# Reordering of the HGRN output normalisation across ScalarE and VectorE, ahead of the first output projection

A Trainium2 kernel in raw Bass, reviewed for correctness before it was run.

## The reference

~~~python
import math
import jax, jax.numpy as jnp
from jax import lax
import numpy as np
D_MODEL = 1024
BATCH = 1
SEQ = 256
DEPTH = 1
HG_HEADS = 4
HG_KDIM = 128
HG_VDIM = 128
HG_WIDTH = HG_HEADS * HG_KDIM
CHUNK = 32
LRU_WIDTH = 512
LRU_BLOCKS = 8
LRU_BLOCK_DIM = LRU_WIDTH // LRU_BLOCKS
CONV_WIDTH = 4
LRU_C = 8.0
D_MIX = HG_WIDTH + LRU_WIDTH
D_IN = 4 * HG_WIDTH + 2 * LRU_WIDTH
D_FF = -(-8 * D_MODEL // (3 * 256)) * 256
EPS = 1e-6
def rms_norm(x, w):
    xf = x.astype(jnp.float32)
    y = xf * lax.rsqrt(jnp.mean(xf * xf, axis=-1, keepdims=True) + EPS)
    return (y * w.astype(jnp.float32)).astype(x.dtype)
def hgrn2_mix(q, f_logit, i, g, lb, norm_w):
    B, S, _ = q.shape
    out_dtype = q.dtype
    qf = jax.nn.silu(q.astype(jnp.float32))
    f = lb + (1.0 - lb) * jax.nn.sigmoid(f_logit.astype(jnp.float32))
    log_f = jnp.log(f)
    k = 1.0 - f
    v = i.astype(jnp.float32)
    n_chunks = S // CHUNK
    def to_chunks(t, d):
        return t.reshape(B, n_chunks, CHUNK, HG_HEADS, d).transpose(1, 0, 3, 2, 4)
    qc, kc, gc, vc = to_chunks(qf, HG_KDIM), to_chunks(k, HG_KDIM), to_chunks(log_f, HG_KDIM), to_chunks(v, HG_VDIM)
    causal = jnp.tril(jnp.ones((CHUNK, CHUNK), dtype=bool))
    def step(state, xs):
        q_, k_, lg, v_ = xs
        b = jnp.cumsum(lg, axis=-2)
        b_last = b[..., -1:, :]
        q_dec = q_ * jnp.exp(b)
        k_dec = k_ * jnp.exp(-b)
        scores = jnp.where(causal, jnp.einsum('bhtk,bhsk->bhts', q_dec, k_dec), 0.0)
        o = jnp.einsum('bhts,bhsv->bhtv', scores, v_) + jnp.einsum('bhtk,bhkv->bhtv', q_dec, state)
        k_state = k_ * jnp.exp(b_last - b)
        new_state = jnp.exp(b_last)[..., 0, :, None] * state + jnp.einsum('bhsk,bhsv->bhkv', k_state, v_)
        return new_state, o
    state0 = jnp.zeros((B, HG_HEADS, HG_KDIM, HG_VDIM), jnp.float32)
    _, o = lax.scan(step, state0, (qc, kc, gc, vc))
    o = o.transpose(1, 0, 3, 2, 4).reshape(B, S, HG_HEADS, HG_VDIM)
    o = o * lax.rsqrt(jnp.mean(o * o, axis=-1, keepdims=True) + EPS) * norm_w.astype(jnp.float32)
    o = o * jax.nn.silu(g.astype(jnp.float32).reshape(B, S, HG_HEADS, HG_VDIM))
    return o.reshape(B, S, HG_WIDTH).astype(out_dtype)
def rglru_mix(xb, gate_b, conv_w, conv_b, wa, ba, wx, bx, a_param):
    B, S, W = xb.shape
    out_dtype = xb.dtype
    x_pad = jnp.pad(xb, ((0, 0), (CONV_WIDTH - 1, 0), (0, 0)))
    xc = conv_b + sum(x_pad[:, tap:tap + S] * conv_w[tap] for tap in range(CONV_WIDTH))
    xc = xc.astype(jnp.float32)
    xblk = xc.reshape(B, S, LRU_BLOCKS, LRU_BLOCK_DIM)
    r = jax.nn.sigmoid(jnp.einsum('bsnd,nde->bsne', xblk, wa.astype(jnp.float32)).reshape(B, S, W) + ba)
    ig = jax.nn.sigmoid(jnp.einsum('bsnd,nde->bsne', xblk, wx.astype(jnp.float32)).reshape(B, S, W) + bx)
    log_a = -LRU_C * r * jax.nn.softplus(-a_param.astype(jnp.float32))
    a = jnp.exp(log_a)
    b_in = jnp.sqrt(-jnp.expm1(2.0 * log_a)) * (ig * xc)
    def combine(lhs, rhs):
        a1, b1 = lhs
        a2, b2 = rhs
        return a1 * a2, a2 * b1 + b2
    _, h = lax.associative_scan(combine, (a, b_in), axis=1)
    y = h * jax.nn.gelu(gate_b.astype(jnp.float32), approximate=True)
    return y.astype(out_dtype)
def first_inputs(seed: int = 0) -> dict:
    key = jax.random.key(seed)
    ks = jax.random.split(key, 20)
    f32 = jnp.float32
    nrm = lambda k, shape, scale: (jax.random.normal(k, shape, f32) * scale)
    s_lru = jax.random.uniform(ks[12], (DEPTH, LRU_WIDTH), f32, 0.9, 0.999) ** (1.0 / LRU_C)
    return {
        'x': nrm(ks[0], (BATCH, SEQ, D_MODEL), 1.0),
        'mix_norm_w': 1.0 + nrm(ks[1], (DEPTH, D_MODEL), 0.02),
        'w_in': nrm(ks[2], (DEPTH, D_MODEL, D_IN), D_MODEL ** -0.5),
        'hg_lb': nrm(ks[3], (DEPTH + 1, HG_WIDTH), 0.5),
        'hg_norm_w': 1.0 + nrm(ks[4], (DEPTH, HG_VDIM), 0.02),
        'conv_w': nrm(ks[5], (DEPTH, CONV_WIDTH, LRU_WIDTH), CONV_WIDTH ** -0.5),
        'conv_b': nrm(ks[6], (DEPTH, LRU_WIDTH), 0.02),
        'lru_wa': nrm(ks[7], (DEPTH, LRU_BLOCKS, LRU_BLOCK_DIM, LRU_BLOCK_DIM), LRU_BLOCK_DIM ** -0.5),
        'lru_ba': nrm(ks[8], (DEPTH, LRU_WIDTH), 0.02),
        'lru_wx': nrm(ks[9], (DEPTH, LRU_BLOCKS, LRU_BLOCK_DIM, LRU_BLOCK_DIM), LRU_BLOCK_DIM ** -0.5),
        'lru_bx': nrm(ks[10], (DEPTH, LRU_WIDTH), 0.02),
        'lru_a': jnp.log(s_lru) - jnp.log1p(-s_lru),
        'w_out': nrm(ks[11], (DEPTH, D_MIX, D_MODEL), D_MIX ** -0.5),
        'ffn_norm_w': 1.0 + nrm(ks[13], (DEPTH, D_MODEL), 0.02),
        'w_gate_up': nrm(ks[14], (DEPTH, D_MODEL, 2 * D_FF), D_MODEL ** -0.5),
        'w_down': nrm(ks[15], (DEPTH, D_FF, D_MODEL), D_FF ** -0.5),
        'final_norm_w': 1.0 + nrm(ks[16], (D_MODEL,), 0.02),
    }
def first_block(x, mix_norm_w, w_in, hg_lb, hg_norm_w, conv_w, conv_b, lru_wa, lru_ba,
              lru_wx, lru_bx, lru_a, w_out, ffn_norm_w, w_gate_up, w_down, final_norm_w):
    lb_all = jnp.cumsum(jax.nn.softmax(hg_lb.astype(jnp.float32), axis=0), axis=0)
    h = x
    for l in range(DEPTH):
        xn = rms_norm(h, mix_norm_w[l])
        proj = jnp.einsum('bsd,de->bse', xn, w_in[l])
        q, f_logit, i_v, g, lru_x, lru_gate = jnp.split(
            proj, [HG_WIDTH, 2 * HG_WIDTH, 3 * HG_WIDTH, 4 * HG_WIDTH, 4 * HG_WIDTH + LRU_WIDTH], axis=-1)
        o_hg = hgrn2_mix(q, f_logit, i_v, g, lb_all[l], hg_norm_w[l])
        o_lru = rglru_mix(lru_x, lru_gate, conv_w[l], conv_b[l], lru_wa[l], lru_ba[l],
                          lru_wx[l], lru_bx[l], lru_a[l])
        mixed = jnp.concatenate([o_hg, o_lru], axis=-1)
        h = h + jnp.einsum('bse,ed->bsd', mixed, w_out[l])
        hn = rms_norm(h, ffn_norm_w[l])
        gate, up = jnp.split(jnp.einsum('bsd,df->bsf', hn, w_gate_up[l]), 2, axis=-1)
        h = h + jnp.einsum('bsf,fd->bsd', jax.nn.silu(gate) * up, w_down[l])
    return rms_norm(h, final_norm_w)
D_MIX_2 = D_MODEL
HEAD_DIM = 64
RET_WIDTH = D_MIX_2 // 2
SB_WIDTH = D_MIX_2 - RET_WIDTH
N_RET_HEADS = RET_WIDTH // HEAD_DIM
N_SB_HEADS = SB_WIDTH // HEAD_DIM
RET_CHUNK = 128
SB_BLOCK = 128
ROPE_BASE = 10000.0
IN_COLS = 4 * RET_WIDTH + 3 * SB_WIDTH
N_KEYS = 128
N_EXPERTS = N_KEYS * N_KEYS
PEER_HEADS = 8
PEER_TOPK = 16
PEER_QDIM = 256
PEER_HALF = PEER_QDIM // 2
PEER_BLOCK = 128
def rms_norm_2(x, gain):
    xf = x.astype(jnp.float32)
    y = xf * lax.rsqrt(jnp.mean(xf * xf, axis=-1, keepdims=True) + EPS)
    return (y * gain.astype(jnp.float32)).astype(x.dtype)
def rotary(x, positions):
    half = HEAD_DIM // 2
    inv_freq = ROPE_BASE ** (-jnp.arange(half, dtype=jnp.float32) / half)
    ang = positions.astype(jnp.float32)[..., None] * inv_freq
    cos = jnp.cos(ang)[:, :, None, :]
    sin = jnp.sin(ang)[:, :, None, :]
    x1 = x[..., :half].astype(jnp.float32)
    x2 = x[..., half:].astype(jnp.float32)
    out = jnp.concatenate([x1 * cos - x2 * sin, x2 * cos + x1 * sin], axis=-1)
    return out.astype(x.dtype)
def retention(q, k, v, positions):
    B, S, H, D = q.shape
    C = RET_CHUNK
    NC = S // C
    q = rotary(q, positions)
    k = rotary(k, positions) * (D ** -0.5)
    log_g = jnp.log1p(-(2.0 ** (-5.0 - jnp.arange(H, dtype=jnp.float32))))
    idx = jnp.arange(C, dtype=jnp.float32)
    rel = idx[:, None] - idx[None, :]
    decay_intra = jnp.where(rel >= 0, jnp.exp(log_g[:, None, None] * jnp.maximum(rel, 0.0)), 0.0)
    xi = jnp.exp(log_g[:, None] * (idx + 1.0))
    zeta = jnp.exp(log_g[:, None] * (C - 1.0 - idx))
    chunk_decay = jnp.exp(log_g * C)
    qc = q.reshape(B, NC, C, H, D)
    kc = k.reshape(B, NC, C, H, D)
    vc = v.reshape(B, NC, C, H, D)
    scores = jnp.einsum('bnihd,bnjhd->bnhij', qc, kc) * decay_intra
    y_intra = jnp.einsum('bnhij,bnjhd->bnihd', scores, vc)
    kv = jnp.einsum('bnjhd,hj,bnjhe->nbhde', kc, zeta, vc).astype(jnp.float32)
    def step(state, kv_i):
        return chunk_decay[None, :, None, None] * state + kv_i, state
    _, states = lax.scan(step, jnp.zeros((B, H, D, D), jnp.float32), kv)
    y_cross = jnp.einsum('bnihd,nbhde,hi->bnihe', qc, states, xi)
    return (y_intra + y_cross).reshape(B, S, H, D)
def head_group_norm(y, gain):
    B, S, H, D = y.shape
    yf = y.astype(jnp.float32)
    mu = jnp.mean(yf, axis=-1, keepdims=True)
    var = jnp.mean(jnp.square(yf - mu), axis=-1, keepdims=True)
    yn = (yf - mu) * lax.rsqrt(var + EPS)
    return yn.reshape(B, S, H * D) * gain.astype(jnp.float32)
def stick_breaking(q, k, v):
    B, S, H, D = q.shape
    NB = S // SB_BLOCK
    q_blocks = q.reshape(B, NB, SB_BLOCK, H, D).transpose(1, 0, 3, 2, 4)
    kt = k.transpose(0, 2, 1, 3)
    vt = v.transpose(0, 2, 1, 3)
    key_pos = jnp.arange(S)
    scale = D ** -0.5
    def block(args):
        qi, start = args
        z = jnp.einsum('bhqd,bhsd->bhqs', qi, kt).astype(jnp.float32) * scale
        q_pos = start + jnp.arange(SB_BLOCK)
        mask = key_pos[None, :] < q_pos[:, None]
        log_beta = jax.nn.log_sigmoid(z)
        log_stay = jnp.where(mask, log_beta - z, 0.0)
        log_w = log_beta + lax.cumsum(log_stay, axis=3, reverse=True) - log_stay
        w = jnp.where(mask, jnp.exp(log_w), 0.0)
        return jnp.einsum('bhqs,bhsd->bhqd', w.astype(vt.dtype), vt)
    starts = jnp.arange(NB) * SB_BLOCK
    out = lax.map(block, (q_blocks, starts))
    return out.transpose(1, 0, 3, 2, 4).reshape(B, S, H, D)
def peer(h, w_query, sub_keys, expert_down, expert_up):
    B, S, Dm = h.shape
    T = B * S
    K = PEER_TOPK
    ht = h.reshape(T, Dm)
    qry = (ht @ w_query).reshape(T, PEER_HEADS, 2, PEER_HALF)
    sub_scores = jnp.einsum('thpc,hpkc->thpk', qry, sub_keys).astype(jnp.float32)
    top_s, top_i = lax.top_k(sub_scores, K)
    cand_s = top_s[:, :, 0, :, None] + top_s[:, :, 1, None, :]
    cand_id = top_i[:, :, 0, :, None] * N_KEYS + top_i[:, :, 1, None, :]
    best_s, best_c = lax.top_k(cand_s.reshape(T, PEER_HEADS, K * K), K)
    expert_id = jnp.take_along_axis(cand_id.reshape(T, PEER_HEADS, K * K), best_c, axis=-1)
    gate = jax.nn.softmax(best_s, axis=-1)
    NBK = T // PEER_BLOCK
    ids = expert_id.reshape(NBK, PEER_BLOCK, PEER_HEADS * K)
    gates = gate.reshape(NBK, PEER_BLOCK, PEER_HEADS * K)
    xs = ht.reshape(NBK, PEER_BLOCK, Dm)
    def block(args):
        xb, ib, gb = args
        u = expert_down[ib]
        a = jnp.einsum('pd,ped->pe', xb, u).astype(jnp.float32)
        act = jax.nn.gelu(a, approximate=False) * gb
        v = expert_up[ib]
        return jnp.einsum('pe,ped->pd', act.astype(xb.dtype), v)
    y = lax.map(block, (xs, ids, gates))
    return y.reshape(B, S, Dm)
def second_inputs(seed: int = 0) -> dict:
    key = jax.random.key(seed)
    ks = jax.random.split(key, 16)
    f32 = jnp.float32
    nrm = lambda k, shape, s: jax.random.normal(k, shape, f32) * s
    return {
        "x": nrm(ks[0], (BATCH, SEQ, D_MODEL), 1.0),
        "c": nrm(ks[1], (BATCH, D_MODEL), 1.0),
        "positions": jnp.broadcast_to(jnp.arange(SEQ, dtype=jnp.int32)[None, :], (BATCH, SEQ)),
        "ada_w": nrm(ks[2], (DEPTH, D_MODEL, 6 * D_MODEL), D_MODEL ** -0.5),
        "ada_b": nrm(ks[3], (DEPTH, 6 * D_MODEL), 0.1),
        "norm1_gain": 1.0 + nrm(ks[4], (DEPTH, D_MODEL), 0.1),
        "norm2_gain": 1.0 + nrm(ks[5], (DEPTH, D_MODEL), 0.1),
        "w_in": nrm(ks[6], (DEPTH, D_MODEL, IN_COLS), D_MODEL ** -0.5),
        "ret_norm_gain": 1.0 + nrm(ks[7], (DEPTH, RET_WIDTH), 0.1),
        "sb_q_gain": 1.0 + nrm(ks[8], (DEPTH, HEAD_DIM), 0.1),
        "sb_k_gain": 1.0 + nrm(ks[9], (DEPTH, HEAD_DIM), 0.1),
        "sb_out_gain": 1.0 + nrm(ks[10], (DEPTH, HEAD_DIM), 0.1),
        "w_out": nrm(ks[11], (DEPTH, D_MIX_2, D_MODEL), D_MIX_2 ** -0.5),
        "peer_w_query": nrm(ks[12], (DEPTH, D_MODEL, PEER_HEADS * PEER_QDIM), D_MODEL ** -0.5),
        "peer_sub_keys": nrm(ks[13], (DEPTH, PEER_HEADS, 2, N_KEYS, PEER_HALF), PEER_HALF ** -0.5),
        "peer_down": nrm(ks[14], (DEPTH, N_EXPERTS, D_MODEL), D_MODEL ** -0.5),
        "peer_up": nrm(ks[15], (DEPTH, N_EXPERTS, D_MODEL), PEER_HEADS ** -0.5),
    }
def second_block(x, c, positions, ada_w, ada_b, norm1_gain, norm2_gain, w_in, ret_norm_gain,
              sb_q_gain, sb_k_gain, sb_out_gain, w_out, peer_w_query, peer_sub_keys,
              peer_down, peer_up):
    B, S, _ = x.shape
    for layer in range(DEPTH):
        mod = jax.nn.silu(c) @ ada_w[layer] + ada_b[layer]
        shift1, scale1, gate1, shift2, scale2, gate2 = jnp.split(mod[:, None, :], 6, axis=-1)
        h = rms_norm_2(x, norm1_gain[layer]) * (1.0 + scale1) + shift1
        proj = h @ w_in[layer]
        r_q, r_k, r_v, r_g, s_q, s_k, s_v = jnp.split(
            proj, np.cumsum([RET_WIDTH] * 4 + [SB_WIDTH] * 2), axis=-1)
        heads_r = lambda t: t.reshape(B, S, N_RET_HEADS, HEAD_DIM)
        heads_s = lambda t: t.reshape(B, S, N_SB_HEADS, HEAD_DIM)
        y_ret = retention(heads_r(r_q), heads_r(r_k), heads_r(r_v), positions)
        y_ret = head_group_norm(y_ret, ret_norm_gain[layer]) * jax.nn.silu(r_g.astype(jnp.float32))
        q_sb = rms_norm_2(heads_s(s_q), sb_q_gain[layer])
        k_sb = rms_norm_2(heads_s(s_k), sb_k_gain[layer])
        y_sb = stick_breaking(q_sb, k_sb, heads_s(s_v))
        y_sb = rms_norm_2(y_sb, sb_out_gain[layer]).reshape(B, S, SB_WIDTH)
        mixed = jnp.concatenate([y_ret.astype(x.dtype), y_sb.astype(x.dtype)], axis=-1) @ w_out[layer]
        x = x + gate1 * mixed
        h2 = rms_norm_2(x, norm2_gain[layer]) * (1.0 + scale2) + shift2
        ffn = peer(h2, peer_w_query[layer], peer_sub_keys[layer], peer_down[layer], peer_up[layer])
        x = x + gate2 * ffn
    return x
def setup_inputs(seed=0):
    out = dict(first_inputs(seed))
    for name, value in second_inputs(seed + 1).items():
        if name != "x":
            out[name + "_2"] = value
    return out
def reference(
    x, mix_norm_w, w_in, hg_lb, hg_norm_w, conv_w, conv_b, lru_wa, lru_ba, lru_wx, lru_bx,
    lru_a, w_out, ffn_norm_w, w_gate_up, w_down, final_norm_w, c_2, positions_2, ada_w_2,
    ada_b_2, norm1_gain_2, norm2_gain_2, w_in_2, ret_norm_gain_2, sb_q_gain_2, sb_k_gain_2,
    sb_out_gain_2, w_out_2, peer_w_query_2, peer_sub_keys_2, peer_down_2, peer_up_2,
):
    x = first_block(
        x, mix_norm_w, w_in, hg_lb, hg_norm_w, conv_w, conv_b, lru_wa, lru_ba, lru_wx, lru_bx,
        lru_a, w_out, ffn_norm_w, w_gate_up, w_down, final_norm_w,
    )
    return second_block(
        x, c_2, positions_2, ada_w_2, ada_b_2, norm1_gain_2, norm2_gain_2, w_in_2,
        ret_norm_gain_2, sb_q_gain_2, sb_k_gain_2, sb_out_gain_2, w_out_2, peer_w_query_2,
        peer_sub_keys_2, peer_down_2, peer_up_2,
    )
_drawn_inputs = setup_inputs
def setup_inputs(seed=0):
    import zlib
    import numpy as np
    out = dict(_drawn_inputs(seed))
    spreads = {}
    factors = {'hg_norm_w': 3.828,
     'lru_ba': 38.463,
     'lru_bx': 24.39,
     'sb_q_gain_2': 2.954,
     'sb_k_gain_2': 2.955,
     'ffn_norm_w': 3.146}
    for name, (base, spread) in spreads.items():
        noise = np.random.default_rng([zlib.crc32(name.encode()), seed]).standard_normal(out[name].shape)
        drawn = base * np.exp(spread * noise) if base else spread * noise
        out[name] = __import__('jax').numpy.asarray(drawn.astype(out[name].dtype))
    for name, factor in factors.items():
        out[name] = (out[name] * factor).astype(out[name].dtype)
    return out
~~~

## The kernel before

This version passed the check below.

Parts that the change does not touch are left out, as marked.

~~~python
import math
from contextlib import ExitStack
import numpy as np
import concourse.bass as bass
from concourse import mybir
ALU = mybir.AluOpType
ACT = mybir.ActivationFunctionType
F32 = mybir.dt.float32
F32R = mybir.dt.float32r
U32 = mybir.dt.uint32
I32 = mybir.dt.int32
AX_X = mybir.AxisListType.X
T = 256
D = 1024
KD = D // 128
FF = 2816
NF = FF // 128
CH = 32
NCH = T // CH
LRU_C = 8.0
EPS = 1e-6
SLOTS = 16
WS = 6
NEXP = 16384
NEG = -3.0e38
VEC = {}
# ... lines 27 to 32 left out
NVEC = _at
CST = {}
# ... lines 35 to 39 left out
NCST = _at
NFIRST = CST["ident"][0]
def shape_constants():
# ... lines 43 to 61 left out
    put("iota", np.tile(np.arange(16), (128, 1)))
# ... lines 63 to 100 left out
def build(nc, xT, vecs, cst, decay, pos, w_in, w_out, w_gu, w_down, ada, w_in2, w_out2, w_q, w_iv, w_sv, w_rv, subk, lru_w,
          peer, out):
    ctx = ExitStack()
    with ctx:
        def sb(name, n, dt=F32):
            return ctx.enter_context(nc.sbuf_tensor(name, [128, n], dt))
        def sem(name):
            return ctx.enter_context(nc.semaphore(name))
        with nc.sbuf_tensor("ring_lo", [128, SLOTS * 1024], F32R) as ring_lo, \
                nc.sbuf_tensor("skip0", [128, 2 * 1024], F32), \
                nc.sbuf_tensor("skip1", [128, 12 * 1024], F32), \
                nc.sbuf_tensor("ahi", [128, 4 * T], F32R) as ahi, nc.sbuf_tensor("alo", [128, 4 * T], F32R) as alo:
# ... lines 113 to 116 left out
        with nc.sbuf_tensor("whi_rows", [128, WS * 1024], F32) as whi_rows, nc.sbuf_tensor("x_rows", [128, 4096], F32) as x_rows:
# ... lines 118 to 127 left out
        with nc.sbuf_tensor("cs_kept", [128, kept], F32), nc.sbuf_tensor("cs_rows", [128, 2048], F32) as cs_rows:
# ... lines 129 to 142 left out
        pb = [ctx.enter_context(nc.psum_tensor(f"pb{i}", [128, 512], F32)) for i in range(8)]
# ... lines 144 to 158 left out
        xk = lambda k: one_(xn, k)
        hi_of = lambda k: one_(xhi, k)
        lo_of = lambda k: one_(xlo, k)
        ah_of = lambda j: one_(ahi, j % 4)
        al_of = lambda j: one_(alo, j % 4)
        kc = lambda k: slice(k * 128, (k + 1) * 128)
        MUL, ADD, SUB, MAX, MIN = ALU.mult, ALU.add, ALU.subtract, ALU.max, ALU.min
        LNEXP, SIGM, GELU = "natural_log_exp_and_others", "sigmoid_and_others", "gelu_and_others"
# ... lines 167 to 171 left out
        HI, LOV, USED = (Steps(sem(n)) for n in ("s_hi_split", "s_rest_split", "s_unit_used"))
        XHI, XLO, GHI, GLO = (Steps(sem(n)) for n in ("s_x_hi", "s_x_rest", "s_glu_hi", "s_glu_rest"))
        PN, AN, VN = (Steps(sem(n)) for n in ("s_pe_norm", "s_act_norm", "s_dve_norm"))
        PH, AH, VH = (Steps(sem(n)) for n in ("s_pe_hgrn", "s_act_hgrn", "s_dve_hgrn"))
        PL, AL, VL = (Steps(sem(n)) for n in ("s_pe_lru", "s_act_lru", "s_dve_lru"))
        PG, AG, VG = (Steps(sem(n)) for n in ("s_pe_ffn", "s_act_ffn", "s_dve_ffn"))
        PM, AM, VM = (Steps(sem(n)) for n in ("s_pe_mod", "s_act_mod", "s_dve_mod"))
        PS, AS, VS = (Steps(sem(n)) for n in ("s_pe_sb", "s_act_sb", "s_dve_sb"))
        PR, AR, VR = (Steps(sem(n)) for n in ("s_pe_ret", "s_act_ret", "s_dve_ret"))
        PQ, AQ, VQ = (Steps(sem(n)) for n in ("s_pe_query", "s_act_query", "s_dve_query"))
        VT, VTI = Steps(sem("s_dve_topk")), Steps(sem("s_dve_ids"))
        AE = Steps(sem("s_act_gate"))
        GL = Steps(sem("s_pool_lru"))
        VD, AD, PU = (Steps(sem(n)) for n in ("s_dve_dots", "s_act_weights", "s_pe_rows"))
        VO = Steps(sem("s_dve_out"))
        ALL = [HI, LOV, USED, XHI, XLO, GHI, GLO, PN, AN, VN, PH, AH, VH, PL, AL, VL, PG, AG, VG, PM, AM, VM, PS, AS, VS,
# ... lines 188 to 239 left out
        SPLIT = [u for g in groups for u in g]
# ... lines 241 to 273 left out
        g1s, g2s = small[:, 112:120], small[:, 120:128]
        sf, ff, kk, lf, bb, eb, kdec, qs, qdec, vtok, kstT, scT = (blk(i) for i in range(12))
        Sst = arena[:, 12 * 1024:14 * 1024]
        lx, xc, lg, gs = xn[:, 0:1024], xn[:, 1024:2048], bb, qs
# ... lines 278 to 289 left out
        SC = [blk(0, 2048), blk(2, 2048)]
# ... lines 291 to 310 left out
        GR = [range(i, i + 2) for i in range(0, 12, 2)] + [range(i, i + 4) for i in range(12, 240, 4)]
        GR += [range(i, i + 2) for i in range(240, 244, 2)] + [range(i, i + 1) for i in range(244, 256)]
        NB = len(GR)
# ... lines 314 to 317 left out
        NS = 4
        ADDED = {"n0": 4, "n1": 6, "n2": 4}
# ... lines 320 to 345 left out
        def pe(e):
# ... lines 347 to 362 left out
            def product(o, u, c, k, xh, xl, start, skip, fresh=False):
                if fresh:
                    e.wait_ge(*XHI.at(fresh))
                e.matmul(o, hi_w(u)[:, c], xh(k), start=start, stop=False, skip_group_check=skip)
                if fresh:
                    e.wait_ge(*XLO.at(fresh))
                e.matmul(o, hi_w(u)[:, c], xl(k), start=False, stop=False, skip_group_check=skip)
            def gemm(us, name, until, mid=None, fresh=None, paced=None):
                b = bank(until)
                where[name] = b
                if fresh is not None:
                    for u in us:
                        e.wait_ge(*HI.at(u))
                    for k in range(KD):
                        for i, u in enumerate(us):
                            o = one_(pb[b], i)
                            product(o, u, kc(k), k, hi_of, lo_of, k == 0 and i == 0, True, (fresh, k) if i == 0 else False)
                            if k == 0:
                                e.wait_ge(*rest_of(u))
                            mm = e.matmul(o, lo_w(u)[:, kc(k)], hi_of(k), start=False, stop=k == KD - 1, skip_group_check=True)
                            if k == KD - 1:
                                mm.then_inc(*USED.up(u))
                    return
                for i, u in enumerate(us):
                    o = one_(pb[b], i)
                    e.wait_ge(*HI.at(u))
                    for k in range(KD):
                        product(o, u, kc(k), k, hi_of, lo_of, k == 0, False, (paced, k) if paced and i == 0 else False)
                    e.wait_ge(*rest_of(u))
                    for k in range(KD - 1):
                        e.matmul(o, lo_w(u)[:, kc(k)], hi_of(k), start=False, stop=False)
                    e.matmul(o, lo_w(u)[:, kc(KD - 1)], hi_of(KD - 1), start=False, stop=True).then_inc(*USED.up(u))
                    if i == 0 and mid is not None:
                        mid()
            def gemm_tok(us4, name, until, mid=None):
                bs = [bank((until[0], (until[1], tile))) for tile in range(2)]
                where[name] = bs
                for i, u in enumerate(us4):
# ... lines 401 to 404 left out
                    for kk_ in range(2):
                        k, cols = 2 * i + kk_, slice(kk_ * 512, (kk_ + 1) * 512)
                        for tile in range(2):
                            o, tok = pb[bs[tile]][:, :], slice(tile * 128, (tile + 1) * 128)
                            e.matmul(o, hi_of(k)[:, tok], hi_w(u)[:, cols], start=k == 0, stop=False)
                            e.matmul(o, lo_of(k)[:, tok], hi_w(u)[:, cols], start=False, stop=False)
                            mm = e.matmul(o, hi_of(k)[:, tok], lo_w(u)[:, cols], start=False, stop=k == KD - 1)
                    mm.then_inc(*USED.up(u))
            def sums(name, keep, until):
# ... lines 414 to 427 left out
            def residual(us8, name, steps_, between):
# ... lines 429 to 445 left out
                for i in range(4):
                    if i == 3:
                        first(3)
                    for j, u in enumerate(us8[2 * i:2 * i + 2]):
                        o = one_(pb[bs[i]], j)
                        for k in range(4):
                            product(o, u, kc(k), k, hi_of, lo_of, False, True, (name, k) if i == 0 and j == 0 else False)
                        for k in range(4):
                            mm = e.matmul(o, lo_w(u)[:, kc(k)], hi_of(k), start=False, stop=k == 3, skip_group_check=True)
                        mm.then_inc(*USED.up(u))
            e.wait_ge(s_x[0], 16)
# ... lines 457 to 507 left out
            for gi in range(2):
                for i in range(2):
# ... lines 510 to 517 left out
                    mm.then_inc(*PL.up("gates" if gi == 1 and i == 1 else ("gates", gi, i)))
            for hp in range(2):
                b = bank((VH, ("hg1", hp)), 6 + hp)
                for hh in range(2):
                    h = 2 * hp + hh
                    for tile in range(2):
                        if h == 0:
# ... lines 525 to 540 left out
            def hg_norm():
                for hp in range(2):
                    b = bank((AH, ("hln", hp)), 4 + hp)
                    e.wait_ge(*AH.at(("hsq", hp)))
                    e.matmul(pb[b][:, :], c_("ones"), half(sq, hp), start=True, stop=True).then_inc(*PH.up(("hn", hp)))
            residual(U_wo, "wo", VN, hg_norm)
            sums("n1", (4, 10), (AN, ("n1", "ln")))
            def fold_sums(half_):
# ... lines 549 to 873 left out
        def act(e):
# ... lines 875 to 896 left out
            def x_hi(name, shift=None):
                for k in range(KD):
                    e.wait_ge(*VN.at((name, "xn", k)))
                    if shift is None:
                        e.activation(hi_of(k), xk(k), ACT.Copy).then_inc(*XHI.up((name, k)))
                    else:
                        e.activation(hi_of(k), xk(k), ACT.Identity, bias=shift(k)).then_inc(*XHI.up((name, k)))
            def out_of(i, us, st_, name, src, dst, func, then, **kw):
                e.wait_ge(*USED.at(us[-1]))
                e.activation(dst, pb[where[src]][:, :], func, **kw).then_inc(*st_.up(then))
            def residual(us8, name, between):
# ... lines 908 to 912 left out
                for i in range(4):
                    new = la.take(us[3], name == "wo") if i == 3 else []
                    split(new[0:1])
                    la.used(2)
                    for j in range(2):
                        e.wait_ge(*VN.at((name, 2 * i + j)))
                        square({"wo": "n1", "wo2": "n3"}[name], 2 * i + j)
                    split(new[1:])
                    if i < 2:
# ... lines 922 to 926 left out
            for k in range(KD):
                if k % 2 == 0:
                    e.wait_ge(s_x[k // 2], 16)
                e.activation(hi_of(k), hk(k), ACT.Copy, scale=mix[:, k:k + 1]).then_inc(*XHI.up(("n0", k)))
                if k == 1:
                    split(first[0:1])
# ... lines 933 to 953 left out
                    e.wait_ge(*VH.at("oml"))
                e.wait_ge(*AH.at(("sf", i)))
                for h in (2 * i, 2 * i + 1):
                    e.activation(one_(ff, h), one_(sf, h), ACT.Identity, scale=oml[:, h:h + 1], bias=lbd[:, h:h + 1]).then_inc(*AH.up(("ff", h)))
                if i == 0:
                    take(U_f[0:2])
                    take(U_f[2:4])
            e.preload_act_table_set(LNEXP)
            e.wait_ge(*AH.at(("ff", 3)))
            e.activation(lf, ff, ACT.Ln).then_inc(*AH.up("lf"))
            take(U_qq[0:2])
            e.wait_ge(*VH.at("bb"))
            e.activation(kdec, bb, ACT.Exp, scale=-1.0).then_inc(*AH.up("enb"))
            e.wait_ge(*VH.at("d"))
            e.activation(sf, sf, ACT.Exp).then_inc(*AH.up("ed"))
            e.activation(eb, bb, ACT.Exp).then_inc(*AH.up("eb"))
            e.preload_act_table_set(SIGM)
            for i in range(2):
                e.wait_ge(*VH.at(("qx", i)))
                e.activation(half(qs, i), half(qdec, i), ACT.Sigmoid).then_inc(*AH.up(("qs", i)))
            take(U_qq[2:4])
            for i in range(2):
                take(U_lx[2 * i:2 * i + 2])
            for tile in range(2):
                e.wait_ge(*PH.at(("kT", tile)))
                e.activation(half(kstT, tile), pb[4 + tile][:, :], ACT.Copy).then_inc(*AH.up(("kT", tile)))
            take(U_i[0:2])
            e.wait_ge(*PN.at("rtok0"))
            e.activation(rtok0, pb[where["rtok0"]][:, 0:2], ACT.Copy).then_inc(*AN.up("rtok0"))
            take(U_i[2:4])
            e.wait_ge(*USED.at(U_i[3]))
            e.wait_ge(*AN.at("rtok0"))
            for tile in range(2):
                e.activation(half(vtok, tile), pb[where["v"][tile]][:, :], ACT.Copy, scale=rtok0[:, tile:tile + 1]).then_inc(*AH.up(("v", tile)))
            for gi, (dst, bias) in enumerate(((ff, "ba"), (lf, "bx"))):
                if gi == 0:
                    e.wait_ge(*VH.at("kk"))
                if gi == 1:
                    e.wait_ge(*VH.at("bb"))
                for i in range(2):
                    e.wait_ge(*PL.at("gates" if gi == 1 and i == 1 else ("gates", gi, i)))
                    for jj in range(2):
                        j = 2 * i + jj
                        e.activation(one_(dst, j), one_(pb[where["gates", gi, i]], jj), ACT.Sigmoid,
                                     bias=vc(bias, j)).then_inc(*AL.up(("gate", gi, j)))
            for j in range(4):
                e.wait_ge(*VL.at(("la", j)))
                e.wait_ge(*VL.at(("xc", j)))
            e.activation(th_, la_, ACT.Tanh, scale=-1.0).then_inc(*AL.up("th"))
            for i in range(2):
                take(U_lg[2 * i:2 * i + 2])
                e.wait_ge(*VL.at(("g3", i)))
                e.activation(half(gx, i), half(gx, i), ACT.Tanh, scale=math.sqrt(2.0 / math.pi)).then_inc(*AL.up(("gt", i)))
            e.preload_act_table_set(LNEXP)
            e.activation(a_, la_, ACT.Exp).then_inc(*AL.up("a"))
            e.wait_ge(*VL.at("e2"))
            e.activation(la_, la_, ACT.Sqrt).then_inc(*AL.up("root"))
            e.wait_ge(*VM.at("fin2"))
            e.activation(finw, fin2, ACT.Sqrt).then_inc(*AM.up("finw"))
            e.preload_act_table_set(SIGM)
            take(U_g[0:2])
            e.wait_ge(*VL.at("y"))
            for k in range(4, 8):
                e.activation(ah_of(k), one_(th_, k - 4), ACT.Copy).then_inc(*XHI.up(("wo", k)))
            take(U_g[2:4])
            for i in range(2):
                e.wait_ge(*VH.at(("gx", i)))
                e.activation(half(gs, i), half(lg, i), ACT.Sigmoid).then_inc(*AH.up(("gs", i)))
            e.wait_ge(*PH.at(("in", NCH - 1)))
            for hp in range(2):
                e.activation(half(sq, hp), pb[6 + hp][:, :], ACT.Square).then_inc(*AH.up(("hsq", hp)))
            e.preload_act_table_set(LNEXP)
            def hg_norm():
                for hp in range(2):
                    e.wait_ge(*PH.at(("hn", hp)))
                    e.activation(half(stdt, 0), pb[4 + hp][:, :], ACT.Ln, scale=1.0 / 128, bias=c_("eps")).then_inc(*AH.up(("hln", hp)))
                    if hp:
                        e.wait_ge(*VH.at(("hg1", 0)))
                    e.wait_ge(*AH.at(("hln", hp)))
                    e.activation(half(rstd, 0), half(stdt, 0), ACT.Exp, scale=-0.5).then_inc(*AH.up(("hr", hp)))
                    e.wait_ge(*VH.at(("hg2", hp)))
                    for k in (2 * hp, 2 * hp + 1):
                        e.activation(hi_of(k), one_(eb, k), ACT.Copy).then_inc(*XHI.up(("wo", k)))
            residual(U_wo, "wo", hg_norm)
            root("n1")
            inv_root("n1")
            x_hi("n1")
            e.preload_act_table_set(SIGM)
            for j in range(NF + 2):
                if j < NF:
                    take([U_gate[j], U_up[j]])
                    s = sgm[j % 4]
                    e.wait_ge(*USED.at(U_up[j]))
                    if j >= 4:
                        e.wait_ge(*GLO.at(j - 4))
                        e.wait_ge(*GHI.at(j - 4))
                    e.activation(s, one_(pb[where["gu", j]], 0), ACT.Sigmoid).then_inc(*AG.up(("sg", j)))
                    e.wait_ge(*VG.at(("glu", j)))
                    if j >= 4:
                        e.wait_ge(*USED.at(U_dn[j - 4]))
                    e.activation(ah_of(j), s, ACT.Copy).then_inc(*GHI.up(j))
                if 2 <= j < NF:
                    take([U_dn[j - 2]], 1)
                if j == 12:
                    e.wait_ge(*VR.at("ang"))
                    e.activation(sinT[:, :], cosT[:, :], ACT.Sin).then_inc(*AR.up("sin"))
                    e.activation(one_(stdt, 1), cosT[:, :], ACT.Sin, scale=0.5).then_inc(*AR.up("sinh"))
                    e.preload_act_table_set(SIGM)
            take(U_dn[NF - 2:], 2, False)
            split(la.fill(la.now + 1))
            e.preload_act_table_set(LNEXP)
            for i in range(4):
                for n in (2 * i, 2 * i + 1):
                    e.wait_ge(*VN.at(("dn", n)))
                    square("n2", n)
            root("n2")
            e.wait_ge(*AN.at(("n2", "ln")))
            e.activation(r2, one_(stdt, 0), ACT.Exp, scale=-0.5).then_inc(*AN.up(("n2", "rstd")))
            e.wait_ge(*VM.at("mod0"))
            x_hi("n2", lambda k: mod[:, k:k + 1])
            def group_rms(name, i, src, between=None):
                if i[0] != "first":
                    e.wait_ge(*VS.at(i))
                e.wait_ge(*AS.at(src[1]))
                if name == ("q", 0):
                    e.wait_ge(*PN.at("n2"))
                e.activation(half(tmp, name[1]), src[0], ACT.Square).then_inc(*AS.up((name, "sq")))
                if between:
                    between()
                e.wait_ge(*PS.at(name))
                e.activation(half(tmp, name[1]), pb[where[name]][:, :], ACT.Ln, bias=c_("eps")).then_inc(*AS.up((name, "ln")))
                e.wait_ge(*AS.at((name, "ln")))
                e.activation(half(tmp, name[1]), half(tmp, name[1]), ACT.Exp, scale=-0.5).then_inc(*AS.up((name, "r")))
            def sb_pair(h):
                if 2 <= h <= 8:
                    for g in (h - 2, h - 1):
                        e.wait_ge(*VS.at(("be2", g)))
                        e.activation(az[g % 4], be[g % 4], ACT.Exp).then_inc(*AS.up(("w", g)))
                if h >= 8:
                    return
                for g in (h, h + 1):
                    e.wait_ge(*PS.at(("z", g)))
                    if h == 0:
                        e.wait_ge(*VM.at(("red", 1)))
                    if g >= 4:
                        e.wait_ge(*PS.at(("out", g - 4)))
                    e.activation(az[g % 4], pb[where["z", g]][:, 0:384], ACT.Abs, scale=0.125).then_inc(*AS.up(("abs", g)))
                for g in (h, h + 1):
                    e.wait_ge(*AS.at(("abs", g)))
                    e.activation(az[g % 4], az[g % 4], ACT.Exp, scale=-1.0).then_inc(*AS.up(("exp", g)))
                for g in (h, h + 1):
                    e.wait_ge(*AS.at(("exp", g)))
                    e.activation(az[g % 4], az[g % 4], ACT.Ln, bias=c_("one")).then_inc(*AS.up(("ln", g)))
            def copy_raw(name, us, i):
                e.wait_ge(*USED.at(us[2 * i + 1]))
                if name == "rk":
                    e.wait_ge(*VR.at(("rq", "out", i)))
                e.activation(half(raw, i), pb[where[name, i]][:, :], ACT.Copy).then_inc(*AR.up((name, "raw", i)))
            def take1(us):
                la.take(us, False)
                split(la.fill(la.now + 1))
# ... lines 1115 to 1316 left out
        def dve(e):
            la = Lookahead(groups)
            def split(new):
                for u in new:
                    e.wait_ge(*HI.at(u))
                    e.tensor_tensor(lo_w(u), slot(u), hi_w(u).bitcast(F32), SUB).then_inc(*LOV.up(u))
            def take(us, n=2, more=True):
                split(la.take(us, more))
# ... lines 1325 to 1333 left out
            def normed(name, scale, rs, shift=None):
                def low(k):
                    e.wait_ge(*XHI.at((name, k)))
                    if shift is None:
                        e.tensor_tensor(lo_of(k), xk(k), hi_of(k).bitcast(F32), SUB).then_inc(*XLO.up((name, k)))
                    else:
                        e.scalar_tensor_tensor(out=lo_of(k), in0=xk(k), scalar=shift(k), in1=hi_of(k).bitcast(F32), op0=ADD,
                                               op1=SUB).then_inc(*XLO.up((name, k)))
                e.wait_ge(*AN.at((name, "rstd")))
                for k in range(KD):
# ... lines 1344 to 1347 left out
            def residual(us8, name, between, gate=None):
                us = [us8[2 * i:2 * i + 2] for i in range(4)]
                nm = {"wo": "n1", "wo2": "n3"}[name]
                for i in range(3):
                    split(la.take(us[i]))
                    if i == 0:
                        between()
                for i in range(4):
                    new = la.take(us[3], name == "wo") if i == 3 else []
                    la.used(2)
                    e.wait_ge(*USED.at(us[i][1]))
# ... lines 1359 to 1372 left out
            for k in range(KD):
                if k % 2 == 0:
                    e.wait_ge(s_x[k // 2], 16)
                e.wait_ge(*XHI.at(("n0", k)))
                e.scalar_tensor_tensor(out=lo_of(k), in0=hk(k), scalar=mix[:, k:k + 1], in1=hi_of(k).bitcast(F32), op0=MUL,
                                       op1=SUB).then_inc(*XLO.up(("n0", k)))
                if k == 1:
                    split(first[0:1])
# ... lines 1381 to 1390 left out
            e.wait_ge(*VH.at("lbm"))
            e.tensor_tensor(e0, vc("lb0", 0, 4), lbm, SUB).then_inc(*VH.up("e0"))
            e.tensor_tensor(e1, vc("lb1", 0, 4), lbm, SUB).then_inc(*VH.up("e1"))
            e.tensor_scalar(sp, vc("la", 0, 4), -1.0, None, MUL).then_inc(*VH.up("sp"))
            e.wait_ge(*VH.at("sp"))
# ... lines 1396 to 1418 left out
            bl = v3(bb, CH)[:, :, CH - 1:CH].broadcast_to([128, 32, CH])
            e.tensor_tensor(v3(sf, CH), bl, v3(bb, CH), SUB).then_inc(*VH.up("d"))
            e.wait_ge(*USED.at(U_qq[1]))
            scaled(half(qdec, 0), where["qq", 0], VH, ("qx", 0))
# ... lines 1423 to 1439 left out
            e.wait_ge(*VH.at(("qs", 1)))
            e.wait_ge(*AH.at("eb"))
            e.tensor_tensor(qdec, qs, eb, MUL).then_inc(*VH.up("qd"))
            for i in range(2):
                take(U_lx[2 * i:2 * i + 2])
# ... lines 1445 to 1450 left out
                        s = 3 - tap
                        e.wait_ge(*VL.at(("xc", j, tap + 1)))
                        e.scalar_tensor_tensor(out=xc[:, j * T + s:(j + 1) * T], in0=lx[:, j * T:(j + 1) * T - s],
                                               scalar=vc("conv", tap * 4 + j), in1=xc[:, j * T + s:(j + 1) * T], op0=MUL,
                                               op1=ADD).then_inc(*VL.up(("xc", j, tap) if tap else ("xc", j)))
            hgm = c_("hgm").bitcast(U32).unsqueeze(1).broadcast_to([128, 4, 128])
            for tile in range(2):
                e.wait_ge(*PH.at(("sc", tile)))
                e.wait_ge(*GL.at("sc0"))
                e.copy_predicated(v3(half(scT, tile), 128), hgm, v3(pb[6 + tile][:, :], 128)).then_inc(*VH.up(("sc", tile)))
            take(U_i[0:2])
            take(U_i[2:4])
            def state_step(c):
                b = 4 + c % 2
                e.wait_ge(*PH.at(("st", c)))
                if c + 1 - NS >= 1:
                    e.wait_ge(*PH.at(("in", c + 1 - NS)))
                if c == 0:
                    e.tensor_copy(Sof(1), pb[b][:, :]).then_inc(*VH.up(("S", 1)))
                    return
                e.wait_ge(*VH.at(("S", c)))
                for h in range(4):
                    hs = slice(h * 128, (h + 1) * 128)
                    ins = e.scalar_tensor_tensor(out=Sof(c + 1)[:, hs], in0=Sof(c)[:, hs],
                                                 scalar=eb[:, h * T + c * CH + CH - 1:h * T + c * CH + CH], in1=pb[b][:, hs],
                                                 op0=MUL, op1=ADD)
                ins.then_inc(*VH.up(("S", c + 1)))
            state_step(0)
            for j in range(4):
                e.wait_ge(*AL.at(("gate", 0, j)))
                e.wait_ge(*GL.at("nsp"))
                e.tensor_scalar(one_(la_, j), one_(ff, j), nsp[:, j:j + 1], None, MUL).then_inc(*VL.up(("la", j)))
            e.wait_ge(*AL.at(("gate", 1, 3)))
            e.tensor_tensor(ig_, ig_, xc, MUL).then_inc(*VL.up("ig"))
            for i in range(2):
                take(U_lg[2 * i:2 * i + 2])
                state_step(2 * i + 1)
                g_, x_ = half(gx, i), half(lg, i)
                e.wait_ge(*USED.at(U_lg[2 * i + 1]))
                scaled(x_, where["lg", i], VL, ("lg", i))
                e.wait_ge(*VL.at(("lg", i)))
                e.tensor_tensor(g_, x_, x_, MUL).then_inc(*VL.up(("g1", i)))
                e.wait_ge(*VL.at(("g1", i)))
                e.tensor_scalar(g_, g_, 0.044715, 1.0, MUL, ADD).then_inc(*VL.up(("g2", i)))
                e.wait_ge(*VL.at(("g2", i)))
                e.tensor_tensor(g_, g_, x_, MUL).then_inc(*VL.up(("g3", i)))
                e.wait_ge(*AL.at(("gt", i)))
                e.scalar_tensor_tensor(out=g_, in0=g_, scalar=1.0, in1=x_, op0=ADD, op1=MUL).then_inc(*VL.up(("g4", i)))
                state_step(2 * i + 2)
            e.wait_ge(*AL.at("a"))
            e.tensor_tensor(la_, a_, a_, MUL).then_inc(*VL.up("a2"))
            e.wait_ge(*VL.at("a2"))
            e.scalar_tensor_tensor(out=la_, in0=la_, scalar=1.0, in1=th_, op0=ADD, op1=MUL).then_inc(*VL.up("e2"))
            state_step(5)
            e.wait_ge(*AL.at("root"))
            e.tensor_tensor(la_, la_, ig_, MUL).then_inc(*VL.up("bi"))
            e.memset(a_[:, 0:1024:T], 0.0).then_inc(*VL.up("a0"))
            e.wait_ge(*VL.at("a0"))
            e.tensor_tensor_scan(th_, a_, la_, 0.0, MUL, ADD).then_inc(*VL.up("h"))
            state_step(6)
            e.wait_ge(*VL.at("h"))
            e.scalar_tensor_tensor(out=th_, in0=gx, scalar=0.5, in1=th_, op0=MUL, op1=MUL).then_inc(*VL.up("y"))
            take(U_g[0:2])
            for k in range(4, 8):
                e.wait_ge(*XHI.at(("wo", k)))
                e.tensor_tensor(al_of(k), one_(th_, k - 4), ah_of(k).bitcast(F32), SUB).then_inc(*XLO.up(("wo", k)))
            for i in range(2):
                e.wait_ge(*USED.at(U_g[2 * i + 1]))
                scaled(half(lg, i), where["g", i], VH, ("gx", i))
            take(U_g[2:4])
            for i in range(2):
                e.wait_ge(*AH.at(("gs", i)))
                e.tensor_tensor(half(gs, i), half(lg, i), half(gs, i), MUL).then_inc(*VH.up(("gs", i)))
            def hg_norm():
                for hp in range(2):
                    e.wait_ge(*AH.at(("hr", hp)))
                    e.scalar_tensor_tensor(out=half(eb, hp), in0=pb[6 + hp][:, :], scalar=vc("hgn"), in1=half(rstd, 0), op0=MUL,
                                           op1=MUL).then_inc(*VH.up(("hg1", hp)))
                    e.wait_ge(*VH.at(("hg1", hp)))
                    e.tensor_tensor(half(eb, hp), half(eb, hp), half(gs, hp), MUL).then_inc(*VH.up(("hg2", hp)))
                    for k in (2 * hp, 2 * hp + 1):
                        e.wait_ge(*XHI.at(("wo", k)))
                        e.tensor_tensor(lo_of(k), one_(eb, k), hi_of(k).bitcast(F32), SUB).then_inc(*XLO.up(("wo", k)))
            residual(U_wo, "wo", hg_norm)
            normed("n1", lambda k: vc("ffn", k), one_(rstd, 0))
            ang, kk_, rr_ = cosT[:, :], one_(stdt, 0), one_(stdt, 1)
            MAGIC = 12582912.0
            c1 = 6.28125
            c2 = float(np.float32(round((2 * math.pi - c1) * 2 ** 21) / 2 ** 21))
            c3 = 2 * math.pi - c1 - c2
            PI_ = 3.1415925
            e.wait_ge(*VR.at("pos"))
            e.tensor_scalar(ang, ang, c_("invf"), None, MUL).then_inc(*VR.up("ang0"))
            e.wait_ge(*VR.at("ang0"))
            e.tensor_scalar(kk_, ang, 1.0 / (2 * math.pi), MAGIC, MUL, ADD).then_inc(*VR.up("ang1"))
            e.wait_ge(*VR.at("ang1"))
            e.tensor_scalar(kk_, kk_, -MAGIC, None, ADD).then_inc(*VR.up("ang2"))
            e.wait_ge(*VR.at("ang2"))
            for i, cc in enumerate((c1, c2, c3)):
                e.scalar_tensor_tensor(out=ang, in0=kk_, scalar=-cc, in1=ang, op0=MUL, op1=ADD).then_inc(*VR.up(("ang3", i)))
                e.wait_ge(*VR.at(("ang3", i)))
            e.tensor_scalar(ang, ang, PI_, -PI_, MIN, MAX).then_inc(*VR.up("ang"))
            def ada_part(n):
                k, c = ada_kc(n)
                o, u = accm[:, c * 1024:(c + 1) * 1024], U_ada[n]
                e.wait_ge(*landed(u))
                if k == 0:
                    if n == 0:
                        e.wait_ge(*VM.at("cs8"))
                    e.tensor_scalar(o, slot(u), cs8[:, 0:1], None, MUL).then_inc(*VM.up(("ada", n)))
                else:
                    e.wait_ge(*VM.at(("ada", n - 3)))
                    e.scalar_tensor_tensor(out=o, in0=slot(u), scalar=cs8[:, k:k + 1], in1=o, op0=MUL, op1=ADD).then_inc(*VM.up(("ada", n)))
            def turn_32(half_):
                e.wait_ge(*VM.at(("ada", 24 * half_ + 23)))
                e.transpose(acct, accm[:, 3072 * half_:3072 * half_ + 3072]).then_inc(*VM.up(("turned", half_)))
            def sums_of_32(half_):
                e.wait_ge(*VM.at(("turned", half_)))
                e.tensor_reduce(red[:, 96 * half_:96 * half_ + 96], v3(acct, 32), AX_X, ADD).then_inc(*VM.up(("red", half_)))
            def take_sums(half_):
                c0 = 24 * half_
                e.wait_ge(*PM.at(("mod", half_)))
                e.tensor_tensor(mod[:, c0:c0 + 24], pb[where["mod", half_]][:, 0:24], vc("adab", c0, 24), ADD).then_inc(*VM.up(("mod", half_)))
                e.wait_ge(*VM.at(("mod", half_)))
            for j in range(NF + 2):
                if j < NF:
                    take([U_gate[j], U_up[j]])
                    s, b = sgm[j % 4], where["gu", j]
                    e.wait_ge(*AG.at(("sg", j)))
                    e.tensor_tensor(s, one_(pb[b], 0), s, MUL).then_inc(*VG.up(("silu", j)))
                    e.wait_ge(*VG.at(("silu", j)))
                    e.tensor_tensor(s, s, one_(pb[b], 1), MUL).then_inc(*VG.up(("glu", j)))
                    e.wait_ge(*GHI.at(j))
                    e.tensor_tensor(al_of(j), s, ah_of(j).bitcast(F32), SUB).then_inc(*GLO.up(j))
                for n_ in ada_at[j]:
                    if n_ < 46:
                        ada_part(n_)
                    if n_ == 23:
                        turn_32(0)
                        sums_of_32(0)
                if 2 <= j < NF:
                    take([U_dn[j - 2]], 1)
                if j == 14:
                    e.wait_ge(*AR.at("sinh"))
                    e.tensor_tensor(rr_, rr_, rr_, MUL).then_inc(*VR.up("rr"))
                    e.wait_ge(*VR.at("rr"))
                    e.tensor_scalar(cosT[:, :], rr_, -2.0, 1.0, MUL, ADD).then_inc(*VR.up("cos"))
            take(U_dn[NF - 2:], 2, False)
            take_sums(0)
            e.scalar_tensor_tensor(out=g1s, in0=mod[:, 8:16], scalar=1.0, in1=vc("n1", 0, 8), op0=ADD, op1=MUL).then_inc(*VM.up("g1a"))
            e.wait_ge(*VM.at("g1a"))
            e.tensor_tensor(g1s, g1s, vc("fin", 0, 8), MUL).then_inc(*VM.up("mod0"))
            new = la.fill(la.now + 1)
            for i in range(4):
                e.wait_ge(*(PG.at(("dn", i)) if i < 3 else USED.at(U_dn[NF - 1])))
                for n_ in (2 * i, 2 * i + 1):
                    e.tensor_tensor(hk(n_), hk(n_), one_(pb[4 + i], n_ % 2), ADD).then_inc(*VN.up(("dn", n_)))
                    if n_:
                        part("n2", n_ - 1)
                if i < 2:
                    split(new[i:i + 1])
            e.wait_ge(*VM.at("mod0"))
            normed("n2", lambda k: g1s[:, k:k + 1], r2, lambda k: mod[:, k:k + 1])
# ... lines 1614 to 1631 left out
            def sb_pair(h):
# ... lines 1633 to 1643 left out
                for g in (h, h + 1):
                    m, p = g % 4, pb[where["z", g]][:, 0:384]
                    e.wait_ge(*VS.at(("be0", g)))
                    e.wait_ge(*AS.at(("ln", g)))
                    e.tensor_tensor(be[m], be[m], az[m], SUB).then_inc(*VS.up(("be1", g)))
                    e.wait_ge(*VS.at(("be1", g)))
                    if g >= 4:
# ... lines 1651 to 1711 left out
            def ret_mean(i):
                e.wait_ge(*PR.at(("ym", i)))
                e.tensor_tensor(half(yr, i), half(yr, i), pb[where["ym", i]][:, :], SUB).then_inc(*VR.up(("yc", i)))
            for h in range(4):
                ret_scores(h)
# ... lines 1717 to 2089 left out
def kernel(**inputs):
# ... lines 2091 to 2130 left out
    for name, v in arrays.items():
        v = _np.ascontiguousarray(v)
        feed[f"in_{name}"] = v
        args.append(nc.dram_tensor(f"in_{name}", v.shape, _mybir.dt.from_np(v.dtype), kind="ExternalInput").ap())
    o = nc.dram_tensor("out_0", (256, 1024), _mybir.dt.float32, kind="ExternalOutput").ap()
# ... lines 2136 to 2139 left out
~~~

## The change

The two head pairs of the HGRN output are normalised by Ln and Exp on ScalarE, and by two products on VectorE. The high and remainder halves are then split for the `w_out` product. The change runs the normalisation of both pairs first and issues the splits afterwards. ScalarE can then begin the second pair's Ln while VectorE is still applying the first pair's scale, so the engines wait on each other less.

~~~diff
--- before.py
+++ after.py
@@ -1030,8 +1030,9 @@
                     if hp:
                         e.wait_ge(*VH.at(("hg1", 0)))
                     e.wait_ge(*AH.at(("hln", hp)))
                     e.activation(half(rstd, 0), half(stdt, 0), ACT.Exp, scale=-0.5).then_inc(*AH.up(("hr", hp)))
+                for hp in range(2):
                     e.wait_ge(*VH.at(("hg2", hp)))
                     for k in (2 * hp, 2 * hp + 1):
                         e.activation(hi_of(k), one_(eb, k), ACT.Copy).then_inc(*XHI.up(("wo", k)))
             residual(U_wo, "wo", hg_norm)
@@ -1527,11 +1528,11 @@
                     e.scalar_tensor_tensor(out=half(eb, hp), in0=pb[6 + hp][:, :], scalar=vc("hgn"), in1=half(rstd, 0), op0=MUL,
                                            op1=MUL).then_inc(*VH.up(("hg1", hp)))
                     e.wait_ge(*VH.at(("hg1", hp)))
                     e.tensor_tensor(half(eb, hp), half(eb, hp), half(gs, hp), MUL).then_inc(*VH.up(("hg2", hp)))
-                    for k in (2 * hp, 2 * hp + 1):
-                        e.wait_ge(*XHI.at(("wo", k)))
-                        e.tensor_tensor(lo_of(k), one_(eb, k), hi_of(k).bitcast(F32), SUB).then_inc(*XLO.up(("wo", k)))
+                for k in range(4):
+                    e.wait_ge(*XHI.at(("wo", k)))
+                    e.tensor_tensor(lo_of(k), one_(eb, k), hi_of(k).bitcast(F32), SUB).then_inc(*XLO.up(("wo", k)))
             residual(U_wo, "wo", hg_norm)
             normed("n1", lambda k: vc("ffn", k), one_(rstd, 0))
             ang, kk_, rr_ = cosT[:, :], one_(stdt, 0), one_(stdt, 1)
             MAGIC = 12582912.0
~~~

## The check

The check is the build for the chip, then a run in the instruction-level simulator with its race detector on. The run must end, and the outputs must be finite and agree with the reference within bounds. The ways it can end:

A. it passes
B. a data race: two accesses to the same memory (SBUF, PSUM or DRAM) that nothing orders, a PSUM bank conflict among them
C. a semaphore race: a wait that different increments can meet, or an increment or clear that is not ordered with a wait and can change what the wait sees
D. deadlock or hang: instructions wait on each other for ever, whether the build finds the cycle, the simulator stops, or the run times out
E. NaN or inf turns up in an output or on the way
F. wrong values: finite, but they differ from the reference by more than the check allows
G. a read of memory that was never written or still holds another tile's data, or an access out of bounds
H. the build refuses the kernel: no space, an operand or instruction that the hardware rules do not allow, or a check of the builder such as low-precision accumulation
I. the chip stops the program with an error

## The review, before the run

**Order on each engine.** ScalarE now issues Ln0, Exp0, Ln1, Exp1, then copies 0 to 3. VectorE issues hg1 0, hg2 0, hg1 1, hg2 1, then remainders 0 to 3.

**`stdt`: the doubtful place.** Both trips use `half(stdt, 0)`. Exp0 reads it and Ln1 overwrites it.
- Before, `e.wait_ge(*VH.at(("hg2", 0)))` stood between them. It implied Exp0's completion through VectorE's wait on `("hr", 0)`.
- Now only the wait on `PH.at(("hn", 1))` lies between, and TensorE's second sum does not depend on Exp0. `VH.at(("hg1", 0))` comes after Ln1.
- What remains is program order on ScalarE for a write after a read. The Trainium skill's "PSUM — Partial Sum Buffer" page describes the ScalarE queue as strict FIFO, and Ln1 starts behind Exp0, so its write should trail Exp0's read of each element.
- The same-engine hazard shown as real is the read after a write, and that is still guarded by `e.wait_ge(*AH.at(("hln", hp)))`.
- Ln0 against Ln1 (write after write) is covered, because ScalarE waited for `("hln", 0)` before Exp0.
- `if hp: e.wait_ge(*VH.at(("hg1", 0)))` was redundant in the old loop. It suits a loop without the hg2 wait, and it sits after the Ln. That suggests this write after read was accepted on program order, but it is not proof. The FFN loop's self-wait on `GHI.at(j - 4)` points mildly the other way, though `GLO` already implies it.

**`rstd`.** Exp1 overwrites what hg1 0 reads. The retained hg1 0 wait orders them. hg1 1 reads after `AH.at(("hr", 1))`. The later n1 root comes after ScalarE's wait on hg2 1. Safe.

**`eb`.** VectorE writes half 1 while half 0 may be waiting to be copied; the columns are disjoint (0–511 and 512–1023). Copies 0 and 1 wait for hg2 0, and copies 2 and 3 wait for hg2 1. Each remainder waits for its own `XHI`, which also orders VectorE's own product before its read. Safe.

**`xhi` and `xlo`.** TensorE's first pass waits for `XHI` and `XLO` per k. The increments of k = 0 and 1 now come later than before and the others keep their place, so nothing that hung on them is weakened. Earlier readers of `xhi` are closed by `USED.at(U_g[3])`, then gx, then ScalarE, as before.

**Counts.** Every producer keeps its order:
- AH: hln0, hr0, hln1, hr1.
- VH: hg1 0, hg2 0, hg1 1, hg2 1.
- XHI and XLO: k = 4 to 7, then 0, 1, 2, 3.

Each has four new-trip increments, as before, with no name added or dropped. Each of these semaphores is still incremented by the same engine in this region, so no wait can be met by a different increment.

**Deadlock.** TensorE issues hn 0 and hn 1 in one loop. Each needs only its hsq and the earlier release of bank 4 or 5; neither needs an `XHI` of k = 0 to 3. The chain is then Ln0, Exp0, hg1 0, hg2 0 beside Ln1; Exp1 needs hg1 0; hg1 1 needs Exp1; the copies need hg2; the remainders need the copies. There is no cycle. Moving the remainders below hg2 1 holds back nothing that ScalarE needs for Exp1.

**PSUM.** ScalarE reads banks 4 and 5, and VectorE reads banks 6 and 7. Their releases stay on hln and hg1. ScalarE's earlier Ln1 reads bank 5 while VectorE may read bank 6, which are different banks.

**Numerics and build.** Operands, shapes, dtypes and formulas are unchanged. Copy needs no new table, since it is filler in every set. No buffer is added.

**Least trust:** Ln1's write to `half(stdt, 0)` after Exp0's read, with no completion wait between. The verdict rests on the race detector accepting in-order execution on one engine for a write after a read.

Chances: A 0.66, B 0.27, C 0.01, D 0.02, E 0.005, F 0.02, G 0.005, H 0.005, I 0.005.

Forecast: A

## The result

The version failed with a data race.

~~~text
RaceCondition: Single-core race (core 0)
WRITE(stdt) without proper synchronization with prior op READ(stdt) which is Activation instruction #95, but this WRITE is only synchronized with Activation instructions through #94.
Prior Instruction I-1759 : ACT Activation wait:S[s_act_hgrn]>=25 out=[dt.float32@rstd_set:[[512, 128], [1, 512]]] in=[dt.float32@stdt_set:[[512, 128], [1, 512]], 0, -0.5, 0] func=ActivationFunctionType.Exp  update:S[s_act_hgrn]++1
Current Instruction I-1761 : ACT Activation wait:S[s_pe_hgrn]>=20 out=[dt.float32@stdt_set:[[512, 128], [1, 512]]] in=[dt.float32@pb5_set:[[512, 128], [1, 512]], dt.float32@cs_set+129:[[949, 128], [1, 1]], 0.0078125, 0] func=ActivationFunctionType.Ln  update:S[s_act_hgrn]++1
~~~

## The repair

A later version passed the same check. Against the failing version:

~~~diff
--- before.py
+++ after.py
@@ -1020,18 +1020,20 @@
                 e.wait_ge(*VH.at(("gx", i)))
                 e.activation(half(gs, i), half(lg, i), ACT.Sigmoid).then_inc(*AH.up(("gs", i)))
             e.wait_ge(*PH.at(("in", NCH - 1)))
             for hp in range(2):
                 e.activation(half(sq, hp), pb[6 + hp][:, :], ACT.Square).then_inc(*AH.up(("hsq", hp)))
             e.preload_act_table_set(LNEXP)
             def hg_norm():
                 for hp in range(2):
                     e.wait_ge(*PH.at(("hn", hp)))
+                    if hp:
+                        e.wait_ge(*AH.at(("hr", 0)))
                     e.activation(half(stdt, 0), pb[4 + hp][:, :], ACT.Ln, scale=1.0 / 128, bias=c_("eps")).then_inc(*AH.up(("hln", hp)))
                     if hp:
                         e.wait_ge(*VH.at(("hg1", 0)))
                     e.wait_ge(*AH.at(("hln", hp)))
                     e.activation(half(rstd, 0), half(stdt, 0), ACT.Exp, scale=-0.5).then_inc(*AH.up(("hr", hp)))
                 for hp in range(2):
                     e.wait_ge(*VH.at(("hg2", hp)))
                     for k in (2 * hp, 2 * hp + 1):
                         e.activation(hi_of(k), one_(eb, k), ACT.Copy).then_inc(*XHI.up(("wo", k)))
~~~

## Why

The fault is in ScalarE's `hg_norm`. Both trips use the same half of `stdt`:
- `e.activation(half(stdt, 0), pb[4 + hp][:, :], ACT.Ln, ...)` writes it.
- `e.activation(half(rstd, 0), half(stdt, 0), ACT.Exp, scale=-0.5)` reads it.

The Ln of trip 1 therefore overwrites what the Exp of trip 0 reads. This is a write after a read on one engine.

**How the two were ordered before.** In the passing version, `e.wait_ge(*VH.at(("hg2", hp)))` closed each trip. VectorE issues hg2 0 only after waiting for hg1 0, and hg1 0 only after `e.wait_ge(*AH.at(("hr", hp)))`. The increment `("hr", 0)` comes from the Exp of trip 0. When ScalarE passed the hg2 0 wait, that Exp was known to be complete, and the Ln of trip 1 came after it.

**What the change removed.** The change put the hg2 wait and the copies into a second `for hp in range(2):`. ScalarE's order became Ln0, Exp0, Ln1, Exp1. Two waits on other engines remain near Ln1:
- `e.wait_ge(*PH.at(("hn", hp)))` comes before it. TensorE's sum for trip 1 waits for a bank and for `("hsq", 1)`, and neither depends on Exp0.
- `if hp: e.wait_ge(*VH.at(("hg1", 0)))` would imply Exp0's completion, but it stands after Ln1. It protects `rstd`, not `stdt`.

**How the message fits.**
- The current instruction is an Ln from `pb5` to `stdt` that waits only on `s_pe_hgrn`. Bank `4 + hp` is 5 for hp = 1, so it is Ln1.
- The prior instruction is an Exp from `stdt` to `rstd` with scale -0.5, waiting on `s_act_hgrn`. That is Exp0, the one Exp of this function that precedes Ln1.
- Exp0 is Activation #95, and Ln1 is ordered only after Activations through #94. #94 is most likely Ln0, because Exp0 waits for `("hln", 0)` and ScalarE has passed that wait by Ln1. The printed lines do not number #94.
- The checker did not count ScalarE's program order as ordering this pair.

**The repair.** Two lines are added before the Ln: `if hp:` and `e.wait_ge(*AH.at(("hr", 0)))`. `("hr", 0)` is Exp0's own completion increment, so Ln1 cannot start until Exp0 has finished reading `stdt`. This is a real ordering, and it does not hide the pair from the checker. It cannot deadlock: Exp0 stands before the wait on the same engine, and Exp0 needs only `("hln", 0)`, which Ln0 raises. Ln1 can still run beside VectorE's hg1 0 and hg2 0, so the overlap is kept.

**What has nothing to do with the fault.** VectorE's regrouping of the remainders into `for k in range(4):` stays unchanged in the passing version. The second ScalarE loop with the copies also stays, although moving the hg2 wait into it is what left the pair unordered. The hg1 0 wait is still needed before Exp1, because Exp1 overwrites the `rstd` that VectorE reads in hg1 0.

Moving the hg1 0 wait above Ln1 would also order the pair, at the price of less overlap (not run).

## On a chip

Nothing shown measures a ScalarE write that follows an unwaited ScalarE read of the same bytes, so harm on a chip is not settled. The Trainium skill's "PSUM — Partial Sum Buffer" page calls the ScalarE queue strict FIFO, and the two instructions walk the same 512 columns in the same order. By inference Ln1's write would trail Exp0's read and only the checker objects, but no measurement here guarantees that.

## The review in hindsight

The review found the exact pair and the removed wait, and still forecast A, with 0.27 on B. It put it correctly: "What remains is program order on ScalarE for a write after a read."

The step that went wrong comes three points later: "That suggests this write after read was accepted on program order". It took a redundant hg1 0 wait placed after the Ln as a sign of what the checker accepts, although it added "but it is not proof". The passing version could not show that, because the hg2 0 wait stood between Exp0 and Ln1 there. It had never tested the bare pair. The placement of the hg1 0 wait shows only that it guards `rstd`.

The FIFO argument concerned how the chip would behave, while the check requires each pair to be ordered in the race detector's sense. The code waits on its own engine's increments again and again, for example `e.wait_ge(*AH.at(("hln", hp)))` between Ln and Exp. That shows program order was not relied on there for read after write. For write after read, no unguarded pair that had passed was cited. With no such precedent, the suspicion was not closed by any line, and B should have led.

The rest agrees with the run as far as it goes: the repair leaves the `rstd` wait, the `eb` order, the increment order and VectorE's new loop untouched, and that version passed.

## What to carry to other kernels

When a loop is split or a wait is moved later, list every buffer that the removed wait ordered through other engines, scratch tiles shared by all trips included. A wait on another engine's result may be the only thing that orders an engine's own read with its next write to the same bytes. This race detector did not accept program order on ScalarE for this write after a read; a wait on the reader's own completion increment did satisfy it. A version that passed is no evidence about a pair that some wait still separated.
